# A change to a kernel

A Trainium2 kernel in raw Bass. Each change is traced through the code before it is run; then its result is given, and at the end why.

## The inputs

From the reference program:

~~~python
D_MODEL = 1024
BATCH = 1
SEQ = 512
DEPTH = 2
DEC_BATCH = 8
DEC_SEQ = 16
PAST_LEN = 128
CHUNK = 64
EPS = 1e-6
BRANCHES = 4
A_HEADS = 8
A_KV_HEADS = 2
A_GROUP = A_HEADS // A_KV_HEADS
A_HEAD_DIM = 64
WINDOW = 128
A_WIN_CHUNKS = WINDOW // CHUNK
A_SCALE = A_HEAD_DIM ** -0.5
N_BUCKETS = 32
MAX_DISTANCE = 128
POOL_WINDOWS = (2, 4, 8, 16)
POOL_GROUPS = 4
POOL_GROUP_DIM = 128
POOL_WIDTH = POOL_GROUPS * POOL_GROUP_DIM
POOL_HIST = max(POOL_WINDOWS) - 1
C_HEADS = 8
C_Q_RANK = 256
C_KV_RANK = 128
C_NOPE_DIM = 64
C_ROPE_DIM = 32
C_V_DIM = 64
C_SCALE = (C_NOPE_DIM + C_ROPE_DIM) ** -0.5
ROPE_BASE = 10000.0
Q_BLOCK = 128
CONV_WIDTH = 512
CONV_K = 31
D_FF = -(-8 * D_MODEL // (3 * 256)) * 256
IN_SIZES = (A_HEADS * A_HEAD_DIM, A_KV_HEADS * A_HEAD_DIM, A_KV_HEADS * A_HEAD_DIM, POOL_WIDTH,
            C_Q_RANK, C_KV_RANK, C_ROPE_DIM, 2 * CONV_WIDTH, BRANCHES * D_MODEL)
IN_COLS = sum(IN_SIZES)
kernel_name = 'hybrid_streaming_encoder_step'
~~~

The reference program's inputs, by name, type and shape:

~~~text
x_prompt: float32 [1, 512, 1024]
x_sample: float32 [8, 16, 1024]
cache_mla_ckv: float32 [2, 8, 128, 128]
cache_mla_kpe: float32 [2, 8, 128, 32]
cache_swa_k: float32 [2, 8, 128, 2, 64]
cache_swa_v: float32 [2, 8, 128, 2, 64]
state_pool: float32 [2, 8, 15, 512]
state_conv: float32 [2, 8, 30, 512]
norm_mix: float32 [2, 1024]
norm_ffn: float32 [2, 1024]
norm_final: float32 [1024]
w_in: float32 [2, 1024, 6816]
swa_sinks: float32 [2, 8]
rel_bias: float32 [32, 8]
w_o_a: float32 [2, 512, 1024]
w_pool: float32 [2, 4, 128, 128]
pool_scale: float32 [2, 512]
w_o_b: float32 [2, 512, 1024]
c_q_norm: float32 [2, 256]
w_uq: float32 [2, 256, 768]
c_kv_norm: float32 [2, 128]
w_uk: float32 [2, 128, 512]
w_uv: float32 [2, 128, 512]
w_o_c: float32 [2, 512, 1024]
conv_w: float32 [2, 31, 512]
conv_b: float32 [2, 512]
conv_ln_g: float32 [2, 512]
conv_ln_b: float32 [2, 512]
w_o_d: float32 [2, 512, 1024]
w_out: float32 [2, 1024, 1024]
w_ff_gate: float32 [2, 1024, 2816]
w_ff_up: float32 [2, 1024, 2816]
w_ff_down: float32 [2, 2816, 1024]
~~~

## The kernel

This version passes the check below. Parts that the changes do not touch are left out, as marked.

~~~python
import math
from contextlib import ExitStack
import concourse.bass as bass
import numpy as np
from concourse import mybir
F32 = mybir.dt.float32
F32R = mybir.dt.float32r
ACT = mybir.ActivationFunctionType
ALU = mybir.AluOpType
AX = mybir.AxisListType
P = 128
L = 2
DM = 1024
KT = DM // P
NP = 512
NB, NQ = 8, 16
NS = NB * NQ
T = NP + NS
# ... lines 19 to 28 left out
TAPS = 31
CH, PH = TAPS - 1, 15
# ... lines 31 to 34 left out
UW = DM
HW = UW // 2
RING = 5
RAW_UNITS = (4, 3)
UNIT_ORDER = (0, 1, 2, 3, 8, 9, 4, 5, 6, 7) + tuple(range(10, 22))
PLACE = {u: n for n, u in enumerate(UNIT_ORDER)}
BIG = float(2.0 ** 100)
V_GMIX, V_GFFN, V_CQN, V_CKVN, V_PSC, V_CB, V_LNG, V_LNB, V_CW, V_SNKP, V_SNKS, NVEC = (
    0, 8, 16, 18, 19, 23, 27, 31, 35, 159, 163, 164)
A_UNITS = 22
M_PAIRS = 4 * KT
CB = 4 * NH + NB
UNITS = A_UNITS + 2 * M_PAIRS + KT
# ... lines 48 to 101 left out
SPLIT_PAIRS = (2, 3, 4, 5, 6, 7)
# ... lines 103 to 112 left out
class Quad:
    def __init__(self, kind, n, index, nk, pair=None, out=None, pairs=None):
        self.kind, self.n, self.index, self.nk = kind, n, index, nk
        self.pair, self.out, self.pairs = pair, out, pairs
        self.g = self.units = 0
        self.before = self.after = None
def _ff_operands():
    ops, loads, quads, units = [], [], [], []
    pool = dve = 0
    def add(load, start, cols, by_pool, summed=None, quad=None):
# ... lines 123 to 130 left out
    def unit(tiles):
        loads.append(Load(tiles, 1))
        units.append(len(ops))
        first = min(4, (tiles + 1) // 2) if tiles < 6 else 4
        add(len(loads) - 1, 0, first * P, True)
        add(len(loads) - 1, first * P, (tiles - first) * P, True)
    def quad(q):
# ... lines 138 to 140 left out
        for i, (load, start, summed) in enumerate(((a, 0, None), (a + 1, HW, F_SUM3), (a, 0, F_SUM2), (a + 1, 0, None),
                                                   (a, HW, F_SUM1), (a + 1, 0, F_SUM4), (a + 1, HW, None))):
            add(load, start, cols, i in POOL_OPS[q.kind], summed, q)
# ... lines 144 to 146 left out
    last, units_since = None, len(units)
    for step in FF_FLOW:
        new = []
        if step[0] in ("gate", "up"):
            new.append(Quad(step[0], len(ops), q, 4, pair=step[1]))
            q += 1
        elif step[0] == "downs":
            for i in range(KT // 2):
                new.append(Quad("down", len(ops) + 7 * i, d, len(step[1]), out=i, pairs=step[1]))
# ... lines 156 to 160 left out
        for v in new:
            v.g, v.before, v.units = len(quads), last, units_since
            if last is not None and not units_since:
                last.after = v
            last, units_since = v, 0
# ... lines 166 to 169 left out
GATE_UP = {(v.pair, v.kind): v for v in FF_QUADS if v.kind != "down"}
DOWNS = {(v.pairs, v.out): v for v in FF_QUADS if v.kind == "down"}
# ... lines 172 to 175 left out
    def __init__(self, sem, per_layer, credit=0):
        self.sem, self.per, self.credit = sem, per_layer, credit
    def at(self, layer, k):
        return layer * self.per + (k + self.credit)
def encoder(nc, io):
    ctx = ExitStack()
    with ctx:
# ... lines 183 to 187 left out
        at = 0
        h_hi, at = sb("h_hi", [P, KT, T], F32R, at)
        h_lo, at = sb("h_lo", [P, KT, T], F32R, at)
        w_raw, w_hi, w_lo = [None] * 2, [None] * 2, [None] * 2
        raw, t_sum = [None] * 4, [None] * 4
        for s in range(2):
            w_raw[s], at = sb(f"w_raw{s}", [P, UW], F32, at)
            raw[s] = w_raw[s]
        for s in range(2):
            w_hi[s], at = sb(f"w_hi{s}", [P, UW], F32R, at)
            w_lo[s], at = sb(f"w_lo{s}", [P, UW], F32R, at)
            if s == 0:
                raw[2], _ = sb("w_raw2", [P, UW], F32, at - 2 * UW * 4)
                raw[3], _ = sb("w_raw3", [P, UW], F32, at - UW * 4)
            else:
                t_sum[F_SUM3], _ = sb("w_sum3", [P, HW], F32, at - 2 * UW * 4)
                t_sum[F_SUM2], _ = sb("w_sum2", [P, HW], F32, at - 2 * UW * 4 + HW * 4)
                t_sum[F_SUM4], _ = sb("w_sum4", [P, HW], F32, at - UW * 4)
        x, at = sb("x", [P, KT, T], F32, at)
        ident, at = sb("ident", [P, P], F32, at)
        ones, at = sb("ones", [P, P], F32, at)
        dup, at = sb("dup", [64, P], F32, at)
        cs, at = sb("cos_sin", [P, T], F32, at)
        bias_p_at = at
        bias_p, at = sb("bias_prompt", [P, 4, P], F32, at)
        bias_s, at = sb("bias_sample", [P, SKEYS], F32, at)
        vec, at = sb("vec", [P, NVEC], F32, at)
        gfin, at = sb("gain_final", [P, KT], F32, at)
        gmix, at = sb("gain_mix", [P, L * KT], F32, at)
        pinv, at = sb("pool_first", [P, 4, 16], F32, at)
        eps, at = sb("eps", [P, 1], F32, at)
        unused, at = sb("unused", [P, 1], F32, at)
        rcol, at = sb("rstd_tokens", [P, T // P], F32, at)
        sg, at = sb("gate", [P, T], F32, at)
        t2a, at = sb("prod0", [P, T], F32, at)
        t2b, at = sb("prod1", [P, T], F32, at)
        t2 = [t2a, t2b]
        sq_at = at
        sq0, at = sb("square0", [P, T], F32, at)
        sq1, at = sb("square1", [P, T], F32, at)
        sq = [sq0, sq1]
        rstd_at = at
        rstd, at = sb("rstd", [P, T], F32, at)
        ff_at = at
        wuq, at = sb("w_uq", [P, 2, NH * P], F32, at)
        wuk, at = sb("w_uk", [P, NH, P], F32, at)
        wuv, at = sb("w_uv", [P, NH * 64], F32, at)
        wpl_at = at
        wpl, at = sb("w_pool", [P, 4, P], F32, at)
        kTs_at = at
        kTs, at = sb("k_sample", [P, NB, SKEYS], F32, at)
        Vs_at = at
        Vs, at = sb("v_sample", [SKEYS, NB, P], F32, at)
        ccT, at = sb("ckv_cache_t", [P, NB, PAST], F32, at)
        cct, at = sb("ckv_cache_tok", [P, NB, P], F32, at)
        kpc, at = sb("kpe_cache", [P, NB, PAST], F32, at)
        ntk, at = sb("ckv_new_tok", [P, NB, P], F32, at)
# ... lines 245 to 248 left out
        cvs, oe = sb("conv_sample", [P, 4, NB, CH + NQ], F32, oe)
# ... lines 250 to 281 left out
        oTs, _ = sb("o_latent_sample", [P, NH, NS], F32, cq_at)
# ... lines 283 to 285 left out
        pw0p, pw1p, pws, pld = sq0, sq1, t2b, [t2a, sg]
        pw0s = pws[:, 0:NB * (PH + NQ)].rearrange("p (b t) -> p b t", b=NB)
        pw1s = pws[:, NB * (PH + NQ):2 * NB * (PH + NQ)].rearrange("p (b t) -> p b t", b=NB)
        S, PT = [sq0, sq1], [t2b, rstd]
# ... lines 290 to 318 left out
        gb, fb = [sg, t2a], [t2b, sq1]
# ... lines 320 to 349 left out
        def signal(name, per, credit=0):
            return Signal(sem(name), per, credit)
# ... lines 352 to 379 left out
        glu1 = sem("second_glu")
        hi_ready = signal("h_high", 3 * KT)
        h_ready = signal("h_split", 3 * KT, 1)
        vec_loaded = signal("vec_loaded", 16)
        bias_loaded = signal("bias_loaded", 16 * (2 + NH))
        wts_loaded = signal("small_weights_loaded", 64)
        cache_loaded = signal("caches_loaded", 80)
# ... lines 387 to 393 stand in the diff
        pool_step = signal("pool_step", 32)
        pooled = signal("pooled", 4)
        ckv_ready = signal("ckv_ready", 1)
        cq_ready = signal("cq_ready", 2)
        kpe_rot = signal("kpe_rotated", 1)
        pads = signal("pads_zeroed", 3)
        wukt_loaded = signal("w_uk_t_loaded", 16)
# ... lines 401 to 457 left out
        def pool_out_s(g):
            return pbs[:, g, :, :].rearrange("p b t -> p (b t)")[:, 0:NS]
        def window_out(t):
            return qT[:, 0:4 * NP].rearrange("p (n t q) -> p n t q", t=4, q=64)[:, :, t, :]
        def window_out_s(t):
            return oc[:, t * NS:(t + 1) * NS]
# ... lines 464 to 472 left out
        def heads(ap):
            return ap.rearrange("p (h q) -> p h q", q=NQ)
# ... lines 475 to 490 left out
        def block_count(pair, name, order):
            return len(order) * SPLIT_PAIRS.index(pair) + order.index(name) + 1
# ... lines 493 to 496 left out
        def read_unit(eng, l, u):
            eng.wait_ge(g_free[u % 2].sem, g_free[u % 2].at(l, 2 * (u // 2) + 2))
        @block.sync
        def _(eng):
# ... lines 501 to 509 left out
            for l in range(L):
# ... lines 511 to 514 left out
                eng.dma_start(vec[:, :], one("vec")).then_inc(vec_loaded.sem, 16)
                def unit(index, s, src, width):
                    eng.wait_ge(w_split.sem, w_split.at(l, index * 2 - 2))
# ... lines 518 to 520 left out
                for s in range(2 if l else 0):
                    unit(s, s, layer_of(io["ws_in"], l * A_UNITS + s), UW)
# ... lines 523 to 527 left out
                with eng.Fori(1, A_UNITS // 2) as i:
                    for s in range(2):
                        unit(i * 2 + s, s, layer_of(io["ws_in"], l * A_UNITS + i * 2 + s), UW)
# ... lines 531 to 535 left out
                read_unit(eng, l, 16)
                read_unit(eng, l, 17)
# ... lines 538 to 541 left out
                eng.dma_start(one("o_v_s")[:, :, PAST - NQ:PAST], heads(vT[:, NP:T])).then_inc(kv_out.sem, 16)
                eng.dma_start(one("o_k_s")[:, :, 0:PAST - NQ], one("k_full")[:, :, NQ:PAST]).then_inc(outs.sem, 16)
                eng.dma_start(one("o_v_s")[:, :, 0:PAST - NQ], one("v_full")[:, :, NQ:PAST]).then_inc(outs.sem, 16)
                with eng.Fori(0, KT // 2) as i:
                    for s in range(2):
                        unit(i * 2 + (A_UNITS + s), s, layer_of(io["ws_gate"], l * M_PAIRS + i * 2 + s), UW)
                with eng.Fori(0, KT // 2) as i:
                    for s in range(2):
                        unit(i * 2 + (A_UNITS + KT + s), s, layer_of(io["ws_proj"], l * M_PAIRS + i * 2 + s), 4 * P)
                def merge_units(first, last):
                    with eng.Fori(first, last) as i:
                        unit(i * 2 + A_UNITS, 0, layer_of(io["ws_gate"], l * M_PAIRS + i), UW)
                        unit(i * 2 + (A_UNITS + 1), 1, layer_of(io["ws_proj"], l * M_PAIRS + i), 4 * P)
# ... lines 555 to 558 left out
                with eng.Fori(0, KT // 2) as i:
                    for s in range(2):
                        unit(i * 2 + (A_UNITS + 2 * M_PAIRS + s), s,
                             layer_of(io["ws_out"], l * KT + i * 2 + s), UW)
                full, down, narrow = l * N_FULL, l * N_DOWN3, l * KT
                last = l * KT
                for r, load in enumerate(FF_LOADS):
# ... lines 566 to 574 left out
                    if width == UW:
# ... lines 576 to 582 left out
                    else:
                        dst, src, last = raw[r % 4][:, 0:width], layer_of(io["ws_fd"], last), last + 1
# ... lines 585 to 590 left out
        def _(eng):
            eng.sem_inc(w_split.sem, w_split.credit)
            eng.sem_inc(lo_pool.sem, lo_pool.credit)
            for l in range(L):
                def split(pair, s, width):
                    eng.wait_ge(w_loaded[s].sem, w_loaded[s].at(l, pair * 16 + 16))
                    for part, cols in enumerate(parts(width)):
                        done = unit_done if part else part_done
                        eng.wait_ge(done.sem, done.at(l, pair * 2 + (s - 1)))
                        eng.sem_inc(passed["pool"], 1)
                        eng.tensor_copy(w_hi[s][:, cols], w_raw[s][:, cols]).then_inc(w_high.sem, 1)
                        eng.wait_ge(w_high.sem, w_high.at(l, pair * 4 + (2 * s + part + 1)))
                        eng.tensor_tensor(w_lo[s][:, cols], w_raw[s][:, cols],
                                          w_hi[s][:, cols].bitcast(F32), ALU.subtract).then_inc(w_split.sem, 1)
                def pairs(first, count, w0, w1):
# ... lines 606 to 612 stand in the diff
                pairs(A_UNITS // 2 + M_PAIRS, KT // 2, UW, UW)
                for n, op in enumerate(FF_OPS):
                    if op.pool:
                        src, hi, lo = ff_operand(n)
                        eng.wait_ge(op_high.sem, op_high.at(l, n + 1))
                        eng.tensor_tensor(lo, src, hi.bitcast(F32), ALU.subtract).then_inc(lo_pool.sem, 1)
        @block.tensor
        def _(eng):
# ... lines 621 to 630 left out
            def product(l, unit, dst, s, k, kk, hi, lo, first=True, last=True):
# ... lines 632 to 634 left out
                for part, (w, r) in enumerate(((wh, hi), (wh, lo), (wl, hi))):
                    for hf, cols in halves:
                        mm = eng.matmul(dst[:, hf, 0:HALF], w, r[k][:, cols] if r in (xu_hi, xu_lo) else r[:, k, cols],
                                        start=first and k == 0 and part == 0,
                                        stop=last and k == kk - 1 and part == 2)
# ... lines 640 to 643 left out
            def products(l, unit, dst, s, kk, hi, lo, first=True, last=True, ready=None):
                for k in range(kk):
                    if ready:
                        ready(k)
                    product(l, unit, dst, s, k, kk, hi, lo, first, last)
# ... lines 649 to 654 left out
            def spread_factor(l, a):
                for g, first, last in spreads:
                    eng.wait_ge(spread_ready.sem, spread_ready.at(l, 2 * a + g + 1))
                    bank = fill(l, ("norm", a, g))
                    eng.matmul(bank[:, 0:(last - first) * P], ones[:, :], t2b[:, first * P:last * P],
# ... lines 660 to 664 left out
            for l in range(L):
# ... lines 666 to 686 left out
                with eng.Fori(3, A_UNITS // 2) as i:
# ... lines 688 to 690 left out
                def merge_tiles(n, first, last):
                    unit = n * 2 + A_UNITS
                    for t in range(first, last):
                        if t % KT == 0:
                            psum(t // KT, n + A_UNITS // 2)
# ... lines 696 to 703 left out
                def first_gate(m, first=0, last=KT):
                    if first == 0:
                        psum(m % 2, A_UNITS // 2 + m // 2)
                    for t in range(first, last):
                        product(l, A_UNITS + m, G[m % 2], m % 2, t, KT, h_hi, h_lo)
                def first_projection(m):
                    psum(m % 2, A_UNITS // 2 + KT // 2 + m // 2)
                    for t in range(4):
                        if m == 0:
                            eng.wait_ge(o_split.sem, o_split.at(l, t + 1))
                        product(l, A_UNITS + KT + m, G[m % 2], m % 2, t, 4, o_hi, o_lo)
# ... lines 715 to 728 left out
                def pool(g):
                    eng.wait_ge(pooled.sem, pooled.at(l, g + 1))
                    for hf, cols in halves:
                        bank = fill(l, ("pool", g, hf))
                        eng.matmul(bank[:, 0:HALF], wpl[:, g, :], pld[g % 2][:, cols], start=True, stop=True)\
                           .then_inc(side.sem, 1)
# ... lines 735 to 740 stand in the diff
                lnv = sq_tiles(0, 4)
                colsum("lnv", lnv, 0, 0)
                colsum("lnv", lnv, 1, 0)
                first_gate(1, 0, 2)
                colsum("lnv", lnv, 2, 0)
                first_gate(1, 2, 4)
# ... lines 747 to 781 left out
                read_unit(eng, l, 17)
# ... lines 783 to 837 left out
                read_unit(eng, l, 20)
                read_unit(eng, l, 21)
# ... lines 840 to 879 left out
                def sample_queries(h):
                    bank = fill(l, ("Cl", h))
                    eng.matmul(heads(bank[:, 0:NS]), wuk[:, h, :], qps[:, :, h, :], start=True, stop=True)\
# ... lines 883 to 1003 left out
                with eng.Fori(1, KT) as m:
                    unit = m * 2 + (A_UNITS + 6 * KT)
                    psum(0, m + (A_UNITS // 2 + 3 * KT))
                    products(l, unit, G[0], 0, KT, h_hi, h_lo)
                    psum(1, m + (A_UNITS // 2 + 3 * KT))
                    products(l, unit + 1, G[1], 1, 4, o_hi, o_lo)
                u0, p0 = A_UNITS + 2 * M_PAIRS, A_UNITS // 2 + M_PAIRS
# ... lines 1011 to 1013 left out
                def weights(n):
                    op = FF_OPS[n]
                    split = lo_pool if op.pool else lo_dve
                    eng.wait_ge(split.sem, split.at(l, op.count))
# ... lines 1018 to 1035 left out
                def block_product(v, i, dst, name, fresh):
                    tiles, wh, wl = weights(v.n + i)
                    for k in range(tiles):
                        if v.kind == "down":
                            hi, lo = f_hi[v.pairs[k], name][:, :], f_lo[v.pairs[k], name][:, :]
                            if v.out == 0:
                                eng.wait_ge(block_split.sem, block_split.at(l, block_count(v.pairs[k], name, LOWS)))
# ... lines 1043 to 1051 left out
                def quad(v):
# ... lines 1053 to 1055 left out
                    elif b.kind == "gate":
                        eng.wait_ge(gate_act.sem, gate_act.at(l, 2 * b.index + 1))
                    elif b.kind == "up":
                        eng.wait_ge(up_first.sem, up_first.at(l, b.index // 2 + 1))
                    else:
                        eng.wait_ge(x_add.sem, x_add.at(l, 6 * b.index + 3))
# ... lines 1062 to 1064 left out
                    elif b.kind == "down":
                        eng.wait_ge(x_add.sem, x_add.at(l, 6 * b.index + 1))
                    elif b.kind == "up":
                        eng.wait_ge(up_second.sem, up_second.at(l, b.index // 2 + 1))
                    else:
                        eng.wait_ge(p_sum.sem, p_sum.at(l, 2 * b.index + 1))
# ... lines 1071 to 1088 left out
                for step in FF_FLOW:
                    if step[0] in ("gate", "up"):
                        last = GATE_UP[step[1], step[0]]
                        quad(last)
# ... lines 1093 to 1095 left out
                    else:
                        first = step[1]
                        for m in range(KT):
                            if m == 2:
                                eng.wait_ge(up_first.sem, up_first.at(l, last.index // 2 + 1))
                                eng.wait_ge(ff_value.sem, ff_value.at(l, 2 * last.pair + 2))
                            if m == 1:
                                eng.wait_ge(p_copy.sem, p_copy.at(l, 5 * last.g + 4))
                                eng.wait_ge(up_second.sem, up_second.at(l, last.index // 2 + 1))
# ... lines 1105 to 1116 left out
        def _(eng):
# ... lines 1118 to 1132 left out
            def row_factor(l, a):
# ... lines 1134 to 1136 left out
                for g, first, last in spreads:
                    bank = filled(eng, l, ("norm", a, g))
                    eng.activation(rstd[:, first * P:last * P], bank[:, 0:(last - first) * P], ACT.Copy)\
# ... lines 1140 to 1163 left out
            for l in range(L):
# ... lines 1165 to 1168 left out
                eng.dma_start(cvs[:, :, :, :].rearrange("p g b t -> p (g b) t"), layer_of(io["conv_hist"], l))\
                   .then_inc(conv_hist.sem, 16)
                for k in range(KT):
                    h_high(l, k)
                if l:
                    read_unit(eng, l, 0)
# ... lines 1175 to 1193 left out
                read_unit(eng, l, 2)
                eng.activation(gate1, gate1, ACT.Sigmoid).then_inc(gate1_done.sem, 1)
                def pool_copy(i):
                    g, free = take(PLACE[8 + i])
                    eng.activation(pbp[:, i, PH:PH + HALF], g[:, 0, 0:HALF], ACT.Copy).then_inc(free, 1)
                    eng.activation(pbp[:, i, PH + HALF:PH + NP], g[:, 1, 0:PT1], ACT.Copy)
                    eng.activation(pbs[:, i, :, PH:PH + NQ], heads(g[:, 1, PT1:HALF]), ACT.Copy).then_inc(free, 1)
# ... lines 1201 to 1203 left out
                for i in range(2, 4):
                    g, free = take(PLACE[2 * i])
                    if i == 2:
                        eng.wait_ge(glu0.sem, glu0.at(l, 1))
                    else:
                        read_unit(eng, l, PLACE[2 * i - 1])
# ... lines 1210 to 1213 left out
                read_unit(eng, l, PLACE[7])
                out = lambda name: layer_of(io[name], l)
                eng.dma_start(out("o_conv_p"), cvp[:, :, NP:NP + CH]).then_inc(hist_out.sem, 16)
                eng.dma_start(out("o_conv_s"), cvs[:, :, :, :].rearrange("p g b t -> p (g b) t"))\
                   .then_inc(hist_out.sem, 16)
                read_unit(eng, l, 10)
                read_unit(eng, l, 11)
# ... lines 1221 to 1237 left out
                eng.activation(kTs[:, :, 64:SKEYS], heads(g[:, 1, PT1:HALF]), ACT.Copy).then_inc(free, 1)
                copy_unit(17, vT)
                for t in range(4):
# ... lines 1241 to 1246 left out
                    eng.activation(qs, heads(g[:, 1, PT1:HALF]), ACT.Copy).then_inc(free, 1)
                def merge_gate(n):
                    eng.wait_ge(unit_done.sem, unit_done.at(l, n * 2 + (A_UNITS + 1)))
                    eng.wait_ge(g_free[1].sem, g_free[1].at(l, n * 2 + A_UNITS))
                    for hf, cols in halves:
                        eng.activation(sg[:, cols], G[0][:, hf, 0:HALF], ACT.Sigmoid).then_inc(g_free[0].sem, 1)
                def branch_high(br, prompt, sample):
                    eng.wait_ge(unit_done.sem, unit_done.at(l, A_UNITS + 2 * KT * br))
                    for t in range(4):
                        eng.activation(as_part(br, o_hi[:, t, 0:NP]), prompt(t), ACT.Copy)
                        eng.activation(o_hi[:, t, NP:T], sample(t), ACT.Copy).then_inc(o_high.sem, 1)
                def first_gate(m):
                    eng.wait_ge(unit_done.sem, unit_done.at(l, A_UNITS + m + 1))
# ... lines 1260 to 1262 left out
                def pool(g):
                    gain = vec[:, V_PSC + g:V_PSC + g + 1]
# ... lines 1265 to 1286 left out
                read_unit(eng, l, 12)
                square(4, ckvT[:, :], 3)
                stds(l, lambda hf: ("lnv", hf), 4 * P)
                read_unit(eng, l, 14)
                read_unit(eng, l, 15)
# ... lines 1292 to 1294 left out
                for t in range(4):
                    eng.wait_ge(ln_scaled.sem, ln_scaled.at(l, t + 1))
                    eng.activation(y[:, t, :], y[:, t, :], ACT.Silu, bias=vec[:, V_LNB + t:V_LNB + t + 1])\
# ... lines 1298 to 1380 left out
                def sample_queries(h):
                    bank = filled(eng, l, ("Cl", h))
                    eng.activation(qls[:, :, h, :], heads(bank[:, 0:NS]), ACT.Copy).then_inc(freed(("Cl", h)), 1)
# ... lines 1384 to 1405 left out
                def s_out(b):
                    bank = filled(eng, l, ("Sv", b))
                    eng.activation(oTs[:, :, NQ * b:NQ * b + NQ], heads(bank[:, 0:P]), ACT.Copy)\
                       .then_inc(freed(("Sv", b)), 1)
                def prompt_high(t):
                    if t == 0:
                        evacuated(eng, l, ("Cv", NH - 2))
                        evacuated(eng, l, ("Cv", NH - 1))
                        eng.wait_ge(unit_done.sem, unit_done.at(l, A_UNITS + 2 * KT * BRANCH_C))
# ... lines 1415 to 1452 left out
                for k in range(KT):
                    x_added(k, A_UNITS // 2 + M_PAIRS)
                    square_x(l, 0, k)
                    eng.activation(hu_hi[:, k, :], x[:, k, :], ACT.Copy, scale=vec[:, V_GFFN + k:V_GFFN + k + 1])\
# ... lines 1457 to 1525 left out
                def quad(v):
                    n, b, gate = v.n, v.before, v.kind == "gate"
                    split = v.kind == "up" and v.pair in SPLIT_PAIRS
                    follows = b is not None and not v.units and b.kind == "up" and b.pair in SPLIT_PAIRS
                    def done(i):
                        eng.wait_ge(op_done.sem, op_done.at(l, n + i + 1))
                    done(0)
# ... lines 1533 to 1541 left out
                    done(1)
                    if b is not None and b.kind == "down":
                        eng.wait_ge(x_add.sem, x_add.at(l, 6 * b.index + 5))
                    elif b is not None and b.kind == "up":
                        eng.wait_ge(ff_value.sem, ff_value.at(l, 2 * b.pair + 1))
                    elif b is not None:
                        eng.wait_ge(p_sum.sem, p_sum.at(l, 2 * b.index + 2))
                    copied(QW, QZ)
                    cast(n + 6)
                    done(2)
                    if b is not None and b.kind == "down":
                        eng.wait_ge(x_add.sem, x_add.at(l, 6 * b.index + 6))
# ... lines 1554 to 1558 left out
                    done(3)
# ... lines 1560 to 1565 left out
                    done(4)
                    copied(QV, u4)
                    cast(n + 9)
                    if split:
                        block_high_made(v.pair, A11)
                    done(5)
                    if gate:
                        eng.wait_ge(p_sum.sem, p_sum.at(l, 2 * v.index + 1))
                        silu_block(gb[1][:, hi_half], gb[1][:, hi_half])
                    cast(n + 10)
                    if split:
                        block_high_made(v.pair, A22)
                    done(6)
                    if gate:
                        silu_block(QV, gb[1][:, lo_half])
                        eng.wait_ge(p_sum.sem, p_sum.at(l, 2 * v.index + 2))
                        silu_block(gb[0][:, hi_half], gb[0][:, hi_half])
                    cast(n + 11)
                    if split and v.after is None:
                        for name in (A12, S3, S1, S2, S4):
                            block_high_made(v.pair, name)
                    elif v.kind == "up" and not split:
# ... lines 1588 to 1590 left out
                for step in FF_FLOW:
                    if step[0] in ("gate", "up"):
                        quad(GATE_UP[step[1], step[0]])
                        continue
                    if step[0] == "downs":
                        for i in range(KT // 2):
                            quad(DOWNS[step[1], i])
                        continue
# ... lines 1599 to 1616 left out
        def _(eng):
# ... lines 1618 to 1631 left out
            def row_factor(l, a):
# ... lines 1633 to 1635 left out
                for g, first, last in spreads:
                    n = last - first
                    eng.tensor_tensor(t2b[:, first * P:last * P].rearrange("p (j t) -> p j t", j=n),
                                      ident[:, :].unsqueeze(1).to_broadcast([P, n, P]),
                                      rcol[:, first:last].unsqueeze(2).to_broadcast([P, n, P]), ALU.mult)\
# ... lines 1641 to 1647 left out
            def hu_low(l, k):
                eng.wait_ge(hi_ready.sem, hi_ready.at(l, 2 * KT + k + 1))
                eng.scalar_tensor_tensor(hu_lo[:, k, :], x[:, k, :], vec[:, V_GFFN + k:V_GFFN + k + 1],
# ... lines 1651 to 1655 left out
            def add_square(l, a, k):
# ... lines 1657 to 1661 left out
                eng.tensor_tensor(ssum[:, :], sq[0][:, :] if k == 1 else ssum[:, :], sq[k % 2][:, :], ALU.add)\
# ... lines 1663 to 1666 left out
            for k in range(1, KT):
# ... lines 1668 to 1670 left out
                eng.tensor_tensor(ssum[:, :], first_sq[0][:, :] if k == 1 else ssum[:, :], first_sq[k][:, :], ALU.add)\
                   .then_inc(sq_added.sem, 1)
            for l in range(L):
# ... lines 1674 to 1679 left out
                for k in range(KT):
# ... lines 1681 to 1687 left out
                    if l == 0:
                        if k == 0:
                            first_out(1, value0)
                        elif k == 1:
                            read_unit(eng, l, 0)
# ... lines 1693 to 1705 left out
                eng.wait_ge(vec_loaded.sem, vec_loaded.at(l, 16))
# ... lines 1707 to 1709 left out
                def glu(i):
                    if i == 0:
                        read_unit(eng, l, 1)
                        eng.wait_ge(gate0.sem, gate0.at(l, 1))
                        eng.wait_ge(conv_hist.sem, conv_hist.at(l, 16))
                        eng.tensor_tensor(cvp[:, 0, CH:CH + NP], sg[:, 0:NP], value0[:, 0:NP], ALU.mult)
                        eng.tensor_tensor(cvs[:, 0, :, CH:CH + NQ], heads(sg[:, NP:T]), heads(value0[:, NP:T]), ALU.mult)\
                           .then_inc(glu0.sem, 1)
                        return
                    if i == 1:
                        eng.wait_ge(gate1_done.sem, gate1_done.at(l, 1))
                        if l == 0:
                            read_unit(eng, l, 3)
                            eng.tensor_tensor(cvp[:, 1, CH:CH + NP], gate1[:, 0:NP], value1[:, 0:NP], ALU.mult)
                            eng.tensor_tensor(cvs[:, 1, :, CH:CH + NQ], heads(gate1[:, NP:T]), heads(value1[:, NP:T]),
                                              ALU.mult).then_inc(glu1, 1)
                            return
                    eng.wait_ge(unit_done.sem, unit_done.at(l, PLACE[2 * i + 1] + 1))
                    read_unit(eng, l, PLACE[2 * i])
                    g, gate = G[1], gate1 if i == 1 else sg
                    eng.tensor_tensor(cvp[:, i, CH:CH + HALF], gate[:, 0:HALF], g[:, 0, 0:HALF], ALU.mult)\
                       .then_inc(g_free[1].sem, 1)
                    eng.tensor_tensor(cvp[:, i, CH + HALF:CH + NP], gate[:, HALF:NP], g[:, 1, 0:PT1], ALU.mult)
                    eng.tensor_tensor(cvs[:, i, :, CH:CH + NQ], heads(gate[:, NP:T]), heads(g[:, 1, PT1:HALF]), ALU.mult)\
                       .then_inc(g_free[1].sem, 1)
# ... lines 1735 to 1743 stand in the diff
                        else:
# ... lines 1745 to 1751 stand in the diff
                                    eng.wait_ge(glu1, 1)
                                elif i:
                                    read_unit(eng, l, PLACE[2 * i + 1])
# ... lines 1755 to 1768 stand in the diff
                        ins = eng.scalar_tensor_tensor(dst, src, w, acc, ALU.mult, ALU.add)
                        if not sample:
                            ins.then_inc(freed(("conv", i)), 1)
                        elif i == 3:
                            ins.then_inc(freed("convs"), 1)
# ... lines 1774 to 1780 stand in the diff
                        eng.memset(pbp[:, :, 0:PH], 0.0).then_inc(hist_zeroed.sem, 1)
                        eng.memset(ntk[:, :, :], 0.0).then_inc(pads.sem, 1)
                        eng.memset(kT[64:128, 0, :], 0.0).then_inc(pads.sem, 1)
                        eng.memset(kT[0:64, 1, :], 0.0).then_inc(pads.sem, 1)
                for u in range(8, 12):
                    read_unit(eng, l, PLACE[u])
                eng.wait_ge(hist_zeroed.sem, hist_zeroed.at(l, 2))
                eng.wait_ge(pool_hist.sem, pool_hist.at(l, 16))
                def pool(g):
                    step = sum(2 * (k + 1) + 3 for k in range(g))
                    src, res = (pbp[:, g, :], pbs[:, g, :, :]), pld[g % 2]
                    for lev in range(g + 1):
# ... lines 1793 to 1796 left out
                        eng.tensor_tensor(dst[0][:, first:PH + NP], src[0][:, first:PH + NP], src[0][:, first - sh:PH + NP - sh],
                                          ALU.add).then_inc(pool_step.sem, 1)
                        eng.tensor_tensor(dst[1][:, :, first:], src[1][:, :, first:],
                                          src[1][:, :, first - sh:PH + NQ - sh], ALU.add).then_inc(pool_step.sem, 1)
# ... lines 1801 to 1808 left out
                    eng.scalar_tensor_tensor(heads(res[:, NP:T]), src[1][:, :, PH:PH + NQ], w, pbs[:, g, :, PH:PH + NQ],
                                             ALU.mult, ALU.subtract).then_inc(pool_step.sem, 1)
                    step += 2
                    eng.wait_ge(pool_step.sem, pool_step.at(l, step))
                    eng.tensor_tensor(res[:, 0:16], src[0][:, PH:PH + 16], pinv[:, g, :], ALU.mult)\
                       .then_inc(pool_step.sem, 1)
                    step += 1
                    eng.wait_ge(pool_step.sem, pool_step.at(l, step))
# ... lines 1817 to 1822 stand in the diff
                        bank = filled(eng, l, ("lnm", hf))
                        ins = eng.scalar_tensor_tensor(y[:, t, cols], bank[:, 0:HALF], -1.0 / (4 * P), y[:, t, cols],
                                                       ALU.mult, ALU.add)
                        if t == 3:
                            ins.then_inc(freed(("lnm", hf)), 1)
                        elif hf:
                            ins.then_inc(ln_centred.sem, 1)
                read_unit(eng, l, 13)
                eng.tensor_tensor(kper[:, :], kper[:, :], cs[0:64, :], ALU.mult).then_inc(kpe_rot.sem, 1)
                scaled(l, 1, lambda hf: ("lnv", hf))
                for t in range(4):
                    eng.scalar_tensor_tensor(y[:, t, :], y[:, t, :], vec[:, V_LNG + t:V_LNG + t + 1], rstd[:, :],
                                             ALU.mult, ALU.mult).then_inc(ln_scaled.sem, 1)
                def branch_low(br, prompt, sample):
                    for t in range(4):
# ... lines 1838 to 1840 left out
                        eng.tensor_tensor(o_lo[:, t, NP:T], sample(t), o_hi[:, t, NP:T].bitcast(F32), ALU.subtract)\
                           .then_inc(o_split.sem, 1)
                def merge(n, m):
                    eng.wait_ge(unit_done.sem, unit_done.at(l, n * 2 + (A_UNITS + 2)))
                    eng.wait_ge(g_free[0].sem, g_free[0].at(l, n * 2 + (A_UNITS + 2)))
                    eng.wait_ge(merged.sem, merged.at(l, n))
                    acc = macc[:, bass.ds(m, 1), :].rearrange("p a t -> p (a t)")
# ... lines 1848 to 1850 left out
                    eng.wait_ge(g_free[1].sem, g_free[1].at(l, n * 2 + (A_UNITS + 2)))
                    eng.tensor_tensor(acc, acc, t2[0][:, :], ALU.add).then_inc(merged.sem, 1)
# ... lines 1853 to 1857 left out
                eng.scalar_tensor_tensor(ckvT[:, :], ckvT[:, :], vec[:, V_CKVN:V_CKVN + 1], rstd[:, :],
                                         ALU.mult, ALU.mult).then_inc(ckv_ready.sem, 1)
                scaled(l, 3, lambda hf: ("cqn", hf))
                for t in range(2):
                    eng.scalar_tensor_tensor(cq[:, t, :], cq[:, t, :], vec[:, V_CQN + t:V_CQN + t + 1], rstd[:, :],
# ... lines 1863 to 1865 left out
                def first_merge(m):
                    eng.wait_ge(unit_done.sem, unit_done.at(l, A_UNITS + KT + m + 1))
# ... lines 1868 to 1870 left out
                    eng.wait_ge(g_free[m % 2].sem, g_free[m % 2].at(l, 2 * (A_UNITS // 2 + KT // 2 + m // 2) + 2))
                    eng.sem_inc(merged.sem, 1)
                def a_front(j):
# ... lines 1874 to 1876 left out
                    if j < 8:
                        bias, scale = bias_p[:, :, P - w:P], A_SCALE
                        sink = vec[:, V_SNKP:V_SNKP + 4]
                    else:
                        bias, scale = bias_s[:, :].unsqueeze(1).to_broadcast([P, 4, w]), A_SCALE
                        sink = vec[:, V_SNKS:V_SNKS + 1].to_broadcast([P, 4])
                    k = 6 * j
                    mx, sd = stat(j, 0), stat(j, 4)
                    eng.scalar_tensor_tensor(s, bank, scale, bias, ALU.mult, ALU.add).then_inc(freed(("As", j)), 1)
# ... lines 1886 to 1897 left out
                def a_back(j):
# ... lines 1899 to 1902 left out
                    eng.tensor_reduce(dn, s, AX.X, ALU.add).then_inc(a_step.sem, 1)
                    eng.wait_ge(a_step.sem, a_step.at(l, bk(j) + 1))
                    eng.wait_ge(a_esink.sem, a_esink.at(l, j + 1))
                    eng.tensor_tensor(dn, dn, es, ALU.add).then_inc(a_step.sem, 1)
# ... lines 1907 to 1953 left out
                def queries(h, hf):
# ... lines 1955 to 1960 left out
                    eng.tensor_tensor(qps[:, :, h, :], heads(bank[:, PT1:HALF]), heads(cs[:, NP:T]), ALU.mult)\
# ... lines 1962 to 1993 left out
                def add_to_x(unit, m):
                    eng.wait_ge(unit_done.sem, unit_done.at(l, unit + 1))
                    for hf, cols in halves:
                        eng.tensor_tensor(x[:, m, cols], G[m % 2][:, hf, 0:HALF], x[:, m, cols], ALU.add)\
                           .then_inc(g_free[m % 2].sem, 1)
                for m in range(KT):
                    eng.wait_ge(x_back[m // 4].sem, x_back[m // 4].at(l, 16))
                    add_to_x(A_UNITS + 2 * M_PAIRS + m, m)
# ... lines 2002 to 2006 left out
                def weight_sums(v, fourth):
# ... lines 2008 to 2027 left out
                    eng.tensor_tensor(t2_, t3, b11, ALU.add).then_inc(t_made.sem, 1)
# ... lines 2029 to 2057 left out
                def act_block(dst, k0, cols):
                    for k in range(4):
                        eng.scalar_tensor_tensor(dst[:, k, :], x[:, k0 + k, cols],
                                                 vec[:, V_GFFN + k0 + k:V_GFFN + k0 + k + 1], rstd[:, cols],
# ... lines 2062 to 2078 left out
                act_sum(af[S1][:, :, :], late[:, :, :], af[A22][:, :, :], ALU.add, 13)
# ... lines 2080 to 2100 left out
                def summed(src, other, dst):
                    eng.tensor_tensor(dst, src, other, ALU.add).then_inc(p_sum.sem, 1)
                def block_summed(pair, name):
# ... lines 2104 to 2108 left out
                    elif name == S1:
                        eng.wait_ge(up_second.sem, up_second.at(l, pair - PLAIN + 1))
                        left, right, op = fb[0][:, hi_half], fb[1][:, hi_half], ALU.add
# ... lines 2112 to 2133 left out
                def quad(v):
                    n, q, pair, up, b = v.n, v.index, v.pair, v.kind == "up", v.before
                    split = up and pair in SPLIT_PAIRS
                    follows = b is not None and not v.units and b.kind == "up" and b.pair in SPLIT_PAIRS
                    def done(i):
# ... lines 2139 to 2151 left out
                    if up:
                        done(3)
# ... lines 2154 to 2172 left out
                    if split:
                        block_low(pair, A11)
                    done(5)
                    summed(QZ, u2, QZ if up else gb[0][:, hi_half])
                    if up:
# ... lines 2178 to 2180 left out
                        done(6)
# ... lines 2182 to 2186 left out
                    if split:
# ... lines 2188 to 2196 left out
                def down_quad(v):
                    n, m, d = v.n, 2 * v.out, v.index
                    def added(src, tile, cols):
                        eng.tensor_tensor(x[:, tile, cols], src, x[:, tile, cols], ALU.add).then_inc(x_add.sem, 1)
                    def copied(k):
                        eng.wait_ge(p_copy.sem, p_copy.at(l, 5 * v.g + k))
                    def done(i):
# ... lines 2204 to 2211 left out
                    done(3)
# ... lines 2213 to 2218 left out
                    done(5)
# ... lines 2220 to 2222 left out
                    done(6)
                    added(QV, m + 1, lo_half)
                def add_down(u, m):
                    eng.wait_ge(op_done.sem, op_done.at(l, FF_UNITS[u] + 2))
                    for hf, cols in halves:
                        eng.tensor_tensor(x[:, m, cols], ff_bank(u)[hf], x[:, m, cols], ALU.add)\
                           .then_inc(g_free[u % 2].sem, 1)
                u = 4 * PLAIN
                for step in FF_FLOW:
                    if step[0] in ("gate", "up"):
                        quad(GATE_UP[step[1], step[0]])
                        continue
                    if step[0] == "downs":
                        for i in range(KT // 2):
                            down_quad(DOWNS[step[1], i])
                        continue
# ... lines 2239 to 2280 left out
def lay_out(d):
# ... lines 2282 to 2301 left out
    order = (3, 1, 0, 2)
# ... lines 2303 to 2307 left out
    def down_block(pairs, block, m):
        return cat([down_t[:, m, :, P * (2 * p + block):P * (2 * p + block + 1)] for p in pairs], 2)
    ff = [t[:, j] for j in range(2 * PLAIN) for t in (gate_t, up_t)]
    fs, fq, fd = [], [], []
    for step in FF_FLOW:
        if step[0] in ("gate", "up"):
# ... lines 2314 to 2326 left out
    vec = cat([cols(d["norm_mix"]), cols(d["norm_ffn"]), cols(d["c_q_norm"]), cols(d["c_kv_norm"]),
               cols(d["pool_scale"]), cols(d["conv_b"]), cols(d["conv_ln_g"]), cols(d["conv_ln_b"]),
               d["conv_w"].reshape(L, TAPS, 4, P).transpose(0, 3, 2, 1).reshape(L, P, 4 * TAPS),
               snk_p, np.repeat(snk, NQ, axis=1)[:, :, None]], 2)
    xs = cat([d["x_prompt"].reshape(NP, DM), d["x_sample"].reshape(NS, DM)], 0)
# ... lines 2332 to 2337 left out
    out = {
        "x": xs.reshape(T, KT, P).transpose(2, 1, 0),
        "ws_in": np.stack([u[n] for n in UNIT_ORDER], 1).reshape(L * A_UNITS, P, UW),
        "ws_gate": cat([tiles(gate[:, :, DM * g:DM * g + DM]) for g in order], 1).reshape(L * M_PAIRS, P, UW),
        "ws_proj": cat([tiles(p) for p in proj], 1).reshape(L * M_PAIRS, P, 4 * P),
        "ws_out": tiles(d["w_out"]).reshape(L * KT, P, UW),
        "ws_ff": np.stack(ff, 1).reshape(L * N_FULL, P, UW),
# ... lines 2345 to 2352 left out
        "vec": vec,
# ... lines 2354 to 2360 left out
        "conv_hist": room(d["state_conv"].reshape(L, NB, CH, 4, P).transpose(0, 4, 3, 1, 2)),
# ... lines 2362 to 2369 left out
def kernel(**inputs):
# ... lines 2371 to 2374 left out
    io = {k: nc.dram_tensor(f"in_{k}", v.shape, F32, kind="ExternalInput").ap() for k, v in arrays.items()}
    for k, shape in OUTPUTS.items():
        io[k] = nc.dram_tensor(k, shape, F32, kind="ExternalOutput").ap()
    io["rel_scr"] = nc.dram_tensor("rel_scr", (NH, CHUNK, RELW), F32, kind="Internal").ap()
    io["x_park"] = nc.dram_tensor("x_park", (P, KT, T), F32, kind="Internal").ap()
# ... lines 2380 to 2394 left out
~~~

## The check

Each version is built for the chip and then run in the instruction-level simulator with its race detector on. The run must end, and the outputs must be finite and agree with the reference within bounds. A version can fail by a data race, a semaphore race, a deadlock, NaN or inf, wrong values, a read of memory that it has not written, or a refusal by the build. The simulator fills memory that was never written with NaN and refuses most reads of bytes that still belong to an earlier tile. The race detector takes semaphore waits and drains, with what follows from them, as order. Queue order serves between TensorE's matmuls and transposes, except in the row-tile case below; on another engine it does not order a compute instruction's write after an earlier compute instruction's read, whatever the distance. It also counts as data races, when nothing orders them, two engines on one PSUM bank and 32-partition quadrant, reads included; two matmuls from different row tiles of one tiling mode into one bank and quadrant; and two Pool instructions in which different Q7 cores both read or both write the same 16 partitions, the cores being counted from each operand's start partition. A wait on an engine's compute instruction covers its earlier compute instructions. Most reads of SBUF or PSUM bytes last written under another tensor's name are refused, padding included.

## Change 1, to the kernel above

~~~diff
--- before.py
+++ after.py
@@ -387,7 +387,8 @@
         conv_hist = signal("conv_hist_loaded", 16)
         pool_hist = signal("pool_hist_loaded", 16)
         hist_zeroed = signal("hist_zeroed", 2)
-        conv_step = signal("conv_step", 8 * (TAPS - 1))
+        conv_step = signal("conv_step", 7 * (TAPS - 1))
+        conv_pool = signal("conv_step_gpsimd", 2 * TAPS - 1)
         ln_centred = signal("ln_centred", 3)
         ln_scaled = signal("ln_scaled", 4)
         silu_done = signal("ln_silu", 4)
@@ -606,7 +607,27 @@
                     with eng.Fori(0, count) as i:
                         split(i + first, 0, w0)
                         split(i + first, 1, w1)
-                pairs(0, A_UNITS // 2, UW, UW)
+                pairs(0, 5, UW, UW)
+                def sample_taps(first, last):
+                    acc, term = heads(y[:, 2, NP:T]), heads(sq1[:, 0:NS])
+                    for tap in range(first, min(last, TAPS)):
+                        src = cvs[:, 2, :, tap:tap + NQ]
+                        w = vec[:, V_CW + TAPS * 2 + tap:V_CW + TAPS * 2 + tap + 1]
+                        if tap == 0:
+                            eng.wait_ge(conv_hist.sem, conv_hist.at(l, 16))
+                            eng.wait_ge(vec_loaded.sem, vec_loaded.at(l, 16))
+                            read_unit(eng, l, PLACE[5])
+                            eng.tensor_scalar(acc, src, w, vec[:, V_CB + 2:V_CB + 3], ALU.mult, ALU.add)\
+                               .then_inc(conv_pool.sem, 1)
+                            continue
+                        eng.wait_ge(conv_pool.sem, conv_pool.at(l, 2 * tap - 1))
+                        eng.tensor_scalar(term, src, w, None, ALU.mult).then_inc(conv_pool.sem, 1)
+                        eng.wait_ge(conv_pool.sem, conv_pool.at(l, 2 * tap))
+                        eng.tensor_tensor(acc, acc, term, ALU.add).then_inc(conv_pool.sem, 1)
+                for pair in range(5, A_UNITS // 2):
+                    for s in range(2):
+                        split(pair, s, UW)
+                        sample_taps(6 * (pair - 5) + 3 * s, 6 * (pair - 5) + 3 * s + 3)
                 pairs(A_UNITS // 2, KT // 2, UW, UW)
                 pairs(A_UNITS // 2 + KT // 2, KT // 2, 4 * P, 4 * P)
                 pairs(A_UNITS // 2 + KT, M_PAIRS - KT, UW, 4 * P)
@@ -735,6 +756,7 @@
                 first_gate(0, 0, 2)
                 evacuated(eng, l, ("conv", 3))
                 evacuated(eng, l, "convs")
+                eng.wait_ge(conv_pool.sem, conv_pool.at(l, 2 * TAPS - 1))
                 for n in range(4):
                     colsum("lnm", [y[:, t, :] for t in range(4)], n)
                 first_gate(0, 2, KT)
@@ -1735,9 +1757,11 @@
                 def refill(l, name):
                     _, bank, k = BANK[name]
                     eng.wait_ge(b_free[bank].sem, b_free[bank].at(l, k))
+                order = [(i, tap, sample) for i in range(2) for tap in range(TAPS) for sample in range(2)]
+                order += [op for tap in range(TAPS) for op in ((2, tap, 0), (3, tap, 0), (3, tap, 1))]
+                steps = [op for op in order if op[1] < TAPS - 1]
                 def conv(first, last):
-                    for n in range(first, last):
-                        i, tap, sample = n // (2 * TAPS), n % (2 * TAPS) // 2, n % 2
+                    for i, tap, sample in order[first:last]:
                         if sample:
                             acc, src = heads(B[5][:, NS * i:NS * i + NS]), cvs[:, i, :, tap:tap + NQ]
                             dst = heads(y[:, i, NP:T])
@@ -1745,7 +1769,6 @@
                             acc, src = B[6 + i % 2][:, 0:NP], cvp[:, i, tap:tap + NP]
                             dst = y[:, i, 0:NP]
                         w = vec[:, V_CW + TAPS * i + tap:V_CW + TAPS * i + tap + 1]
-                        step = 2 * (TAPS - 1) * i + 2 * tap + sample
                         if tap == 0:
                             if not sample:
                                 if i == 1 and l == 0:
@@ -1755,14 +1778,14 @@
                                 else:
                                     eng.wait_ge(glu0.sem, glu0.at(l, 1))
                                 refill(l, ("conv", i))
-                            if n == 0:
+                            if (i, sample) == (0, 0):
                                 eng.wait_ge(hist_zeroed.sem, hist_zeroed.at(l, 1))
                                 eng.wait_ge(conv_hist.sem, conv_hist.at(l, 16))
                                 refill(l, "convs")
                             eng.tensor_scalar(acc, src, w, vec[:, V_CB + i:V_CB + i + 1], ALU.mult, ALU.add)\
                                .then_inc(conv_step.sem, 1)
                             continue
-                        eng.wait_ge(conv_step.sem, conv_step.at(l, step - 1))
+                        eng.wait_ge(conv_step.sem, conv_step.at(l, steps.index((i, tap - 1, sample)) + 1))
                         if tap < TAPS - 1:
                             eng.scalar_tensor_tensor(acc, src, w, acc, ALU.mult, ALU.add).then_inc(conv_step.sem, 1)
                             continue
@@ -1774,7 +1797,7 @@
                 done = 0
                 for i in range(4):
                     glu(i)
-                    last = done + (6, 30, 24)[i] if i < 3 else 8 * TAPS
+                    last = done + (6, 30, 24)[i] if i < 3 else 7 * TAPS
                     conv(done, last)
                     done = last
                     if i == 1:
@@ -1817,6 +1840,7 @@
                     eng.tensor_tensor(res[:, 0:16], res[:, 0:16], pbp[:, g, PH:PH + 16], ALU.subtract)\
                        .then_inc(pooled.sem, 1)
                 pool(0)
+                eng.wait_ge(conv_pool.sem, conv_pool.at(l, 2 * TAPS - 1))
                 pool(1)
                 for t in range(4):
                     for hf, cols in halves:
~~~

### Trace

1. Hunks in order.
- Signals: `conv_step` shrinks from 8*(TAPS-1) to 7*(TAPS-1) = 210; new `conv_pool`, 2*31-1 = 61 per layer.
- Pool: `pairs(0, 11)` becomes `pairs(0, 5)` plus static pairs 5..10 with `sample_taps`. These read `cvs[:, 2]` and `vec`, and write `y[:, 2, NP:T]` and `sq1[:, 0:NS]`.
- TensorE: a wait for all of `conv_pool` before the "lnm" column sums.
- Vector: an explicit `order` and `steps`, 7*TAPS conv operations, and `conv_step` waits from `steps.index`.
- Vector: a `conv_pool` wait between `pool(0)` and `pool(1)`.

2. Count of `conv_step`. `order` has 2*31*2 = 124 entries for groups 0 and 1, then 31*3 = 93, so 217 = 7*31, the new upper `last`. `steps` drops tap 30: 120 + 90 = 210, the new constant. Increments are made exactly where tap < 30.

3. Waits by hand. (0,1,0) waits for index 0 + 1 = 1. (0,1,1) waits for 2. (2,1,0) follows (2,0,0),(3,0,0),(3,0,1) at indices 120..122, and waits for 121. (3,30,1) waits for the position of (3,29,1), 209 + 1 = 210. Each names the producer of its accumulator, and all increments come from Vector in list order, so an early increment cannot stand in for a later one. The next layer adds 210 and begins flush.

4. Chunks of the conv. 6, 30 and 24 give 60, all inside group 0 (62 entries). The rest, 60..217, follows `glu(3)`. Group 2 therefore never precedes its `glu`, nor does group 3.

5. PSUM banks. Do groups 2 and 3 now collide by being interleaved? `B[6 + i % 2]` gives bank 6 to group 2 and bank 7 to group 3. Refill at (2,0,0) needs group 0's release and (3,0,0) group 1's; both lie before entry 124. `B[5]` holds samples at columns NS*i; the group 2 columns simply go unused. "convs" is freed at i == 3 with sample, the last entry. TensorE waits for ("conv", 3), issued after (2,30,0), so `y[:, 2, 0:NP]` is covered as an earlier Vector instruction. `n == 0` became `(i, sample) == (0, 0)` under `tap == 0`: the same operation.

6. Pool tap ranges. Pair 5 does taps 0..2 then 3..5; pair 7 does 12..14 and 15..17; pair 10 with s = 0 has range(30, 31), and s = 1 has range(33, 31), empty. All 31 taps run once. Increments: 1 + 30*2 = 61, the constant. Tap 1 waits for 1 before writing `term`, then 2 before the add; tap 2 waits for 3, so the earlier add has read `term` and written `acc`. Tap 30 waits for 59 and 60 and ends at 61. These waits supply the ordering of dependent accesses on Pool.

7. Does Pool read `cvs[:, 2]` before it is written? The history columns come by DMA under `conv_hist.at(l, 16)`. The new columns come from `glu(2)`. `PLACE[5]` is 7, so `read_unit` waits for `g_free[1].at(l, 8)`. The eighth release is made by the second `g_free[1]` increment of `glu(2)`, sitting on the `cvs[:, i, :, CH:CH + NQ]` write itself. Closed. `vec` is guarded by `vec_loaded.at(l, 16)`.

8. Earlier users of `sq1`. Vector's norm additions read `sq[k % 2]`, and feed-forward uses `fb[1]`; both precede `glu(2)` on Vector, and ScalarE's squares were awaited by those additions. Pool's wait on `glu(2)` covers them. `pool(0)` has one level; pool scratch `pw1p` = `sq1` is needed only from the second level, in `pool(1)`, and the new wait for 61 stands just before it. The level's destination line is left out, but the names `pw0p, pw1p = sq0, sq1` fit this.

9. Earlier users of the `y` bytes. Formerly `y` was first written at tap 30 of group 0, after `glu(3)`; now Pool writes after `glu(2)`. Could an overlay be live in between? The placement of `y`, `value0`, `value1` and `gate1` is left out. By their printed uses, the gate and value tiles are last read in `glu(0)` and `glu(1)`, before the awaited `glu(2)`. Nothing printed lives across that gap. TensorE work of the previous layer is covered through `glu(2)`'s `unit_done` wait.

10. Later users. The column sums read `y` after TensorE's wait for 61. Vector's centring follows its own wait and `filled` on "lnm"; ScalarE's work on normalised `y` follows `ln_scaled`. The next `conv_hist` DMA overwrites `cvs`; its waits are partly left out, but ScalarE reaches it only after layer work downstream of those sums. Vector's remaining conv writes touch `y[:, 2, 0:NP]` and other groups, disjoint bytes.

11. Deadlock between Pool and the rest? Tap 0 needs `glu(2)`, hence units 6 and 7, whose weights are in pair 3, split before pair 5. Vector before it runs only 36 conv entries. Vector's wait for 61 needs the split of pair 10, s = 0, which waits for `unit_done` at 19, unit 18 finished. Do G releases up to there need Vector past `pool(0)`? The Vector text after the glus releases no G bank before the merges; printed copies of units such as 17 are ScalarE's, ahead of its pool part. TensorE's wait stands after `first_gate(0, 0, 2)`, unit 22, whose split Pool performs after its last tap and without needing the sums. Some copy lines are left out, yet no cycle shows.

12. Operand rules. All Pool operands are SBUF: `y`, `sq1`, `cvs`, `vec`; no PSUM, which GpSimd cannot reach. Shapes are [128, 8, 16] throughout. Each core serves the same 16 partitions in every new instruction since all start at partition 0. The accumulator is written by tap 0 before it is read, and `term` by the multiply first. Two pointer scalars are both fp32.

13. Values. Multiply then add in fp32, as two instructions, replaces the one-instruction form for taps 1 to 30, at most a rounding-level change. Bias, weight column `TAPS * 2 + tap` and source window match the Vector formula for i = 2.

14. Weighing. Counts, waits and ranges agree, and no fault was found. The riskiest new access is Pool's early write into `y[:, 2, NP:T]` and `sq1`, closed on its front by `read_unit(eng, l, PLACE[5])` and behind by the two waits for `2 * TAPS - 1`. The residual doubt is the hidden overlay of `y`. The forecast is a pass.

Verdict before the run: it passes the check (chance of passing: 80 in 100).

### Result

The version passed the check. It also gave the right result on a Trainium2 chip.

## Why change 1 passed

A near version failed with a data race:

~~~text
RaceCondition: Single-core race (core 0)
WRITE(square1_80) without proper synchronization with prior op READ(square1_80) which is Pool instruction #155, but this WRITE is only synchronized with Pool instructions through #63.
Prior Instruction I-1458 :  PL TensorTensor wait:S[conv_step_gpsimd]>=60 out=[dt.float32@conv_out_92_set+1792:[[2560, 128], [1, 128]]] in=[dt.float32@conv_out_92_set+1792:[[2560, 128], [1, 128]], dt.float32@square1_80_set:[[640, 128], [1, 128]]] op=AluOpType.add  update:S[conv_step_gpsimd]++1
[cut]
~~~

From that version to this one:

~~~diff
--- before.py
+++ after.py
@@ -1841,4 +1841,5 @@
                        .then_inc(pooled.sem, 1)
                 pool(0)
+                eng.wait_ge(conv_pool.sem, conv_pool.at(l, 2 * TAPS - 1))
                 pool(1)
                 for t in range(4):
~~~

The change lets Pool build the group 2 sample convolution with scratch `heads(sq1[:, 0:NS])` while Vector continues. The same buffer is pool scratch, `pw0p, pw1p, pws, pld = sq0, sq1, t2b, [t2a, sg]`. The easiest place to break is therefore Vector's next write to `sq1`.

What keeps it right is `eng.wait_ge(conv_pool.sem, conv_pool.at(l, 2 * TAPS - 1))` between `pool(0)` and `pool(1)`. It waits for 61, the count after 1 + 2*30 Pool increments.

The near version differs only by lacking that line. Its message names the prior read, I-1458: the Pool add that waits for `conv_step_gpsimd` at 60, the tap 30 add, reading `square1`. The racing write is not identified. It is likely a `pool(1)` level on Vector that goes into `pw1p`; the line that picks `dst` is left out. The TensorE wait for 61 protects the column sums, which Vector meets only after `pool(1)`.

The rest holds: 217 entries, 210 `conv_step` increments, and `read_unit(eng, l, PLACE[5])` covers the new columns of `cvs` before tap 0. The deciding rule, from the check's rules and the message, is that a write needs a synchronised order after another engine's read. The GPSIMD page of the Trainium skill agrees: completion gates whatever waits on the instruction's semaphore.

The trace in hindsight. The forecast was right. Step 8 decided it: it found `pw1p` = `sq1`, placed its first use in `pool(1)`, and tied it to the wait for 61, the line whose removal gives the race. Recounted: 124 + 93 = 217, 120 + 90 = 210, `PLACE[5]` = 7 with release 8, and 36 conv entries before `glu(2)`.

Steps 8, 9, 10 and 11 rested partly on left-out lines: the level destination, the placement of `y`, waits before the history DMA, and some bank copies. The pass settles the doubts on the `y` overlay and on deadlock for this version. The near message supports step 8 but does not name the writer.

To carry over. When work moves to another engine and borrows a scratch buffer, find that buffer's next writer under every alias and check that it waits for the final increment of the moved chain. A wait that guards only the result on a third engine does not cover a scratch reuse that comes earlier.
